# A change to a kernel

A Trainium2 kernel in raw Bass. Each change is traced through the code before it is run; then its result is given, and at the end why.

## The inputs

From the reference program:

~~~python
D_MODEL = 1024
BATCH = 1
SEQ = 256
DEPTH = 2
CHUNK = 64
N_MIXERS = 2
N_HEADS_A = 16
HEAD_DIM_A = D_MODEL // N_HEADS_A
LEFT_CHUNKS = 8
BAND = (LEFT_CHUNKS + 1) * CHUNK
REL_CLIP = 128
N_HEADS_B = 16
HEAD_DIM_B = D_MODEL // N_HEADS_B
SB_BLOCK = 128
D_FF = 2816
ALPHA = (2.0 * DEPTH) ** 0.25
BETA = (8.0 * DEPTH) ** -0.25
LN_EPS = 1e-5
N_A_LAYERS = (DEPTH + N_MIXERS - 1) // N_MIXERS
N_B_LAYERS = DEPTH // N_MIXERS
kernel_name = "hybrid_chunked_relbias_stickbreaking_macaron_deepnorm"
_drawn_inputs = setup_inputs
def setup_inputs(seed: int = 0) -> dict:
    key = jax.random.key(seed)
    ks = jax.random.split(key, 16)
    d_sc = D_MODEL ** -0.5
    f_sc = D_FF ** -0.5
    x = jax.random.normal(ks[0], (BATCH, SEQ, D_MODEL), jnp.float32)
    def qkv_weights(k, n):
        kq, kk, kv = jax.random.split(k, 3)
        wq = jax.random.normal(kq, (n, D_MODEL, D_MODEL), jnp.float32) * d_sc
        wk = jax.random.normal(kk, (n, D_MODEL, D_MODEL), jnp.float32) * d_sc
        wv = jax.random.normal(kv, (n, D_MODEL, D_MODEL), jnp.float32) * (d_sc * BETA)
        return jnp.concatenate([wq, wk, wv], axis=-1)
    w_qkv_a = qkv_weights(ks[1], N_A_LAYERS)
    w_o_a = jax.random.normal(ks[2], (N_A_LAYERS, D_MODEL, D_MODEL), jnp.float32) * (d_sc * BETA)
    rel_bias = jax.random.normal(ks[3], (2 * REL_CLIP + 1, N_HEADS_A), jnp.float32) * 0.5
    w_qkv_b = qkv_weights(ks[4], N_B_LAYERS)
    w_o_b = jax.random.normal(ks[5], (N_B_LAYERS, D_MODEL, D_MODEL), jnp.float32) * (d_sc * BETA)
    ffn_w_gate = jax.random.normal(ks[6], (DEPTH, 2, D_MODEL, D_FF), jnp.float32) * d_sc
    ffn_w_up = jax.random.normal(ks[7], (DEPTH, 2, D_MODEL, D_FF), jnp.float32) * d_sc
    ffn_w_down = jax.random.normal(ks[8], (DEPTH, 2, D_FF, D_MODEL), jnp.float32) * (f_sc * BETA)
    ln_g = 1.0 + 0.02 * jax.random.normal(ks[9], (DEPTH, 3, D_MODEL), jnp.float32)
    ln_b = 0.02 * jax.random.normal(ks[10], (DEPTH, 3, D_MODEL), jnp.float32)
    return {"x": x, "w_qkv_a": w_qkv_a, "w_o_a": w_o_a, "rel_bias": rel_bias,
            "w_qkv_b": w_qkv_b, "w_o_b": w_o_b, "ffn_w_gate": ffn_w_gate,
            "ffn_w_up": ffn_w_up, "ffn_w_down": ffn_w_down, "ln_g": ln_g, "ln_b": ln_b}
def setup_inputs(seed=0):
    import zlib
    import numpy as np
    out = dict(_drawn_inputs(seed))
    spreads = {}
    factors = {'rel_bias': 4.443}
    for name, (base, spread) in spreads.items():
        noise = np.random.default_rng([zlib.crc32(name.encode()), seed]).standard_normal(out[name].shape)
        drawn = base * np.exp(spread * noise) if base else spread * noise
        out[name] = __import__('jax').numpy.asarray(drawn.astype(out[name].dtype))
    for name, factor in factors.items():
        out[name] = (out[name] * factor).astype(out[name].dtype)
    return out
~~~

## The kernel

This version passes the check below. Parts that the changes do not touch are left out, as marked.

~~~python
from contextlib import ExitStack
import concourse.bass as bass
from concourse import mybir
F32 = mybir.dt.float32
F32R = mybir.dt.float32r
ALU = mybir.AluOpType
ACT = mybir.ActivationFunctionType
AX_X = mybir.AxisListType.X
P = 128
SEQ, D, FF, HEADS, HD = 256, 1024, 2816, 16, 64
DEPTH = 2
ROWS = SEQ // P
KD = D // P
KF = FF // P
HALF = D // 2
CHUNK_F = 256
CHUNKS = FF // CHUNK_F
CLIP = 128
ATT_CHUNK = 64
GROUP = 4
GROUPS = HEADS // GROUP
PAIRS = HEADS // 2
SCALE = HD ** -0.5
ALPHA = (2.0 * DEPTH) ** 0.25
EPS = 1e-5
MASKED = -1e30
EARLY = [(k // 4, k % 4, k % 4 + 1) for k in range(8)] + [(2, 0, 2), (2, 2, 4), (3, 0, 2), (3, 2, 4)]
WARM_UP = 7
FIRST_ROW = 2 * CHUNK_F + SEQ
TURN_BETWEEN = [(6, 0), (7, 1)]
TURN_BETWEEN_MIX = [(3, 0), (5, 1)]
HELD = 3
RAW = 4
SPLIT = 5
UNITS_FFN = 2 * CHUNKS + KF // 2
VPARTS = 2
UNITS_MIX = 2 * VPARTS + PAIRS + GROUPS
FFN_UNIT = [0, UNITS_FFN + UNITS_MIX, 2 * UNITS_FFN + UNITS_MIX, 3 * UNITS_FFN + 2 * UNITS_MIX]
MIX_UNIT = [UNITS_FFN, 3 * UNITS_FFN + UNITS_MIX]
UNITS = 4 * UNITS_FFN + 2 * UNITS_MIX
FFN_NORM = [0, 2, 3, 5]
MIX_NORM = [1, 4]
PIECES = [(0, 2), (2, 4), (4, 8)]
PARTS = len(PIECES)
QUARTER = D // 4
NORMS = 3 * DEPTH
NORM_UNIT = [MIX_UNIT[0], FFN_UNIT[1], FFN_UNIT[2], MIX_UNIT[1], FFN_UNIT[3], UNITS]
NORM_SCALE = [(2 * ALPHA, 4 * EPS), (ALPHA, EPS), (2 * ALPHA, 4 * EPS)] * DEPTH
MIX_ORDERS = [
    [("v", 0, 0), ("v", 0, 1), ("qk", 0), ("v", 1, 0), ("qk", 1), ("qk", 2), ("v", 1, 1), ("qk", 3),
     ("qk", 4), ("qk", 5), ("qk", 6), ("o", 0), ("qk", 7), ("o", 1), ("o", 2), ("o", 3)],
    [("v", 0, 0), ("v", 0, 1), ("qk", 0), ("v", 1, 0), ("qk", 1), ("v", 1, 1), ("qk", 2), ("qk", 3),
     ("qk", 4), ("qk", 5), ("o", 0), ("qk", 6), ("o", 1), ("qk", 7), ("o", 2), ("o", 3)]]
RELEASED = [("v", 0, 0), ("v", 0, 1), ("qk", 0), ("qk", 1), ("qk", 2), ("qk", 3), ("qk", 4), ("v", 1, 0),
            ("qk", 5), ("v", 1, 1), ("qk", 6), ("qk", 7), ("o", 0), ("o", 1), ("o", 2), ("o", 3)]
FILL_FIRST = [("v", 0, (0, 1, 2, 3))]
FILL = [[("v", 0, (4, 5))], [("v", 0, (6, 7))], [("v", 1, (0, 1))], [("v", 1, (2, 3))], [("v", 1, (4, 5, 6, 7))],
        [("o", 0, 0, 0)], [("o", 1, 0, 0)],
        [("o", 0, 0, 1), ("o", 0, 1, 0), ("o", 0, 1, 1), ("o", 1, 0, 1), ("o", 2, 0, 0)]]
FILL_TURNED = [("o", 2, 0, 1)]
BEFORE_PAIRS = [[("v", 0, (0, 1))], [("v", 0, (2, 3))]]
BETWEEN_QK = [[("v", 0, (4, 5, 6, 7))], [("v", 1, (2, 3, 4))], [("o", 0, 0, 0)]]
BEHIND_TURN = [[("v", 1, (0, 1))], [("v", 1, (5, 6, 7))], [("o", 1, 0, 0)]]
LAST_PAIRS = [[("o", 0, 0, 1), ("o", 0, 1, 0), ("o", 1, 0, 1), ("o", 2, 0, 0)], [("o", 2, 0, 1)], [("o", 0, 1, 1)]]
LAST_OUT = [("o", 1, 1, 0), ("o", 1, 1, 1), ("o", 2, 1, 0), ("o", 2, 1, 1), ("o", 3, 1, 0)]
V_COPIED = {1: 0, 4: 1}
FFN_SLOTS = [j % 4 for j in range(24)] + [4, 0, 1, 2, 3, 0, 4, 2, 3]
DOUBLE = (0,)
MIX_SLOTS = [[0, 1, 4, 2, 3, 0, 3, 4, 1, 0, 4, 1, 0, 2, 3, 4], [0, 1, 4, 2, 3, 0, 4, 1, 3, 4, 1, 3, 2, 0, 3, 4]]
SLOT = [slot for m in range(DEPTH) for part in (FFN_SLOTS, MIX_SLOTS[m], FFN_SLOTS) for slot in part]
assert len(SLOT) == UNITS and len(FFN_SLOTS) == UNITS_FFN
assert all(sorted(RELEASED) == sorted(order) and len(order) == UNITS_MIX for order in MIX_ORDERS)
def mix_unit(m, *unit):
    return MIX_UNIT[m] + MIX_ORDERS[m].index(unit)
def uses_done(n):
    for m, at in enumerate(MIX_UNIT):
        if at <= n < at + UNITS_MIX:
            return at + RELEASED.index(MIX_ORDERS[m][n - at]) + 1
    return n + 1
def former(n):
    return max((k for k in range(n) if SLOT[k] == SLOT[n]), default=None)
HI_EARLY = [7, 8, None, None, 12, 13, None, 16]
HI_LATE = [None, 9, 10, 11, None, 14, 15, 17]
LO_EARLY = [None, 8, None, None, 12, 13, None, 16]
LO_LATE = [7, 9, 10, 11, None, 14, 15, 17]
KEYS = 384
SPANS = [(256, 384), (0, 256)]
DIAG = 128
def build(nc, x_in, first_in, units, bias, ln_g, ln_b, table, out):
    with ExitStack() as ctx:
        def sb(name, shape, dt=F32):
            return ctx.enter_context(nc.sbuf_tensor(name, shape, dt))
        def sem(name):
            return ctx.enter_context(nc.semaphore(name))
        raw = [sb(f"raw{s}", [P, 2048]) for s in range(RAW)]
        w_hi = [sb(f"w_hi{s}", [P, 2048], F32R) for s in range(SPLIT)]
        w_lo = [sb(f"w_lo{s}", [P, 2048], F32R) for s in range(SPLIT)]
# ... lines 98 to 106 left out
        def in_hT(which, name, shape):
            size = 4 * shape[1] * shape[2]
            place[which] += size
            assert place[which] <= room[which]
            return nc.alloc_sbuf_tensor_at(name, shape, F32, offset=place[which] - size)
        first = nc.alloc_sbuf_tensor_at("first", [P, KD * FIRST_ROW], F32, offset=room[1] - 4 * KD * FIRST_ROW)
# ... lines 113 to 122 left out
        both = sb("both", [P, 2, SEQ])
# ... lines 124 to 143 left out
        psum = ctx.enter_context(nc.psum_tensor("psum", [P, 8, 512], F32))
        GU = [[psum[:, 0, :], psum[:, 1, :]], [psum[:, 2, :], psum[:, 3, :]]]
        TILE = [psum[:, 2:4, :], psum[:, 0:2, :]]
        TURN = psum[:, 4, :]
        Y = [[psum[:, 5, :], psum[:, 6, :]], [psum[:, 7, :], psum[:, 3, :]]]
        def XT(piece):
            a, b = PIECES[piece]
            return psum[:, 4 + piece, 0:(b - a) * P]
        Y_MIX = [[psum[:, 7, :], psum[:, 2, :]], [psum[:, 3, :], psum[:, 1, :]]]
        QK = psum[:, 2:4, :]
        SCORES = [psum[:, 0:2, 0:KEYS], psum[:, 5:7, 0:KEYS]]
        HEADOUTS = psum[:, 4, :].rearrange("p (k n) -> p k n", k=2)
        HEADOUT = [psum[:, 4, p * SEQ:(p + 1) * SEQ] for p in range(2)]
        def V_ACC(part, r):
            return psum[:, r if part == 0 else 7, :]
        raw_loaded = [sem(f"raw_loaded{s}") for s in range(RAW)]
        hi_done, lo_done, unit_used = sem("hi_done"), sem("lo_done"), sem("unit_used")
        early_loaded = [sem(f"early_loaded{i}") for i in range(len(EARLY))]
        first_x_loaded, half_loaded = sem("first_x_loaded"), sem("half_loaded")
        half_hi, half_lo = sem("half_hi"), sem("half_lo")
        early_hi, early_lo = sem("early_hi"), sem("early_lo")
        x_loaded = sem("x_loaded")
        norm_loaded = sem("norm_loaded")
        first_hi, first_lo = sem("first_hi"), sem("first_lo")
        xT_psum, xT_hi_done, xT_lo_done = sem("xT_psum"), sem("xT_hi_done"), sem("xT_lo_done")
        gu_done = sem("gu_done")
        small_copied, summed = sem("small_copied"), sem("summed")
# ... lines 171 to 178 left out
        qk_copied, qk_ready = sem("qk_copied"), sem("qk_ready")
# ... lines 180 to 189 left out
        def as_gu(t):
            return t.rearrange("p (k n) -> p k n", k=KD // 2) if isinstance(t, bass.AP) else as_gu(t[:])
        def as_qkv(t):
            return t[:].rearrange("p (k n) -> p k n", k=KD)
        def as_rows(t):
            return t.rearrange("p (k n) -> p k n", k=2) if isinstance(t, bass.AP) else as_rows(t[:])
        def early_part(i):
            n, a, b = EARLY[i]
            if n < 2:
                return first[:, i * FIRST_ROW:i * FIRST_ROW + 2 * CHUNK_F].rearrange("p (k n) -> p k n", k=1)
            return as_gu(raw[n])[:, a:b, :]
        def first_half(j):
            return first[:, j * CHUNK_F:(j + 1) * CHUNK_F].rearrange("p (w n) -> p w n", w=2)
        def split_half(t, j):
            block = as_gu(t)[:, 0, :].rearrange("p (w j n) -> p j w n", w=2, j=2)
            return block[:, j, :, :]
        def first_x(k):
            return first[:, k * FIRST_ROW + 2 * CHUNK_F:(k + 1) * FIRST_ROW]
        def first_block(k, a=0, b=FIRST_ROW):
            return first[:, k * FIRST_ROW + a:k * FIRST_ROW + b], first_in[k * P:(k + 1) * P, a:b]
        def loads(n):
            return n // RAW
        def steps(f, c, j):
            return c * 2 + (f * 2 * (CHUNKS - 1) + j + 1)
        def hT_count(f, c, j=1):
            return c * 2 + (f * (2 * CHUNKS - 1) + j + 1)
        def early_wait(eng, n, k, early, done):
            for i, piece in enumerate(EARLY):
                if piece[:2] == (n, k) and piece[2] < 4:
                    eng.wait_ge(early, sum(x[2] < 4 for x in EARLY[:i + 1]))
                elif piece[:2] == (n, k):
                    eng.wait_ge(done, n + 1)
        def wait_v(eng, m, part, r):
            if r == 0:
                eng.wait_ge(v_done, m * VPARTS + part + 1)
            else:
                eng.wait_ge(unit_used, uses_done(mix_unit(m, "v", part, 1)))
        @block.sync
        def _(sp):
            def slot_free(n):
                sp.wait_ge(lo_done, n - RAW + 1)
            def load_first():
                sp.dma_start(*first_block(0, 0, CHUNK_F)).then_inc(half_loaded, 16)
                for k in range(1, KD):
                    sp.dma_start(*first_block(k)).then_inc(early_loaded[k], 16)
            def load_unit(n):
                s = n % RAW
                if n >= RAW + 2:
                    slot_free(n)
                for half in range(2):
                    sp.dma_start(as_rows(raw[s])[:, half, :], as_rows(units[n - 2])[:, half, :]
                                 ).then_inc(raw_loaded[s] if n >= RAW else early_loaded[KD + 2 * (n - 2) + half], 16)
            load_first()
            for n in range(2, UNITS):
# ... lines 244 to 247 left out
            for half in range(2):
                sp.wait_ge(x_ready, before_last + 2 + half)
                cols = slice(half * HALF, (half + 1) * HALF)
                sp.dma_start(out[0, 0:P, cols], x[:, 0, cols]).then_inc(stored, 16)
            for q in range(4):
                sp.wait_ge(x_ready, before_last + PARTS + q + 1)
# ... lines 254 to 257 left out
        def _(pe):
            def unit_ready(n):
                pe.wait_ge(lo_done, n + 1)
            def transpose_x(t, r, pieces):
                for piece in pieces:
                    pe.wait_ge(x_ready, ((t - 1) * ROWS + r) * PARTS + piece + 1)
                    if r > 0:
                        pe.wait_ge(xT_lo_done, ROWS * PARTS * (t - 1) + piece + 1)
                    a, b = PIECES[piece]
                    for k in range(a, b):
                        last = pe.transpose(XT(piece)[:, (k - a) * P:(k - a + 1) * P],
                                            x[:, r, k * P:(k + 1) * P], ident[:])
                    last.then_inc(xT_psum, 1)
            def xT_ready(t, r, k):
                for piece, (a, _) in enumerate(PIECES):
                    if a == k:
                        pe.wait_ge(xT_lo_done, (ROWS * (t - 1) + r) * PARTS + piece + 1)
            def three(acc, st, mv, first, last):
                pe.matmul(acc, st[0], mv[0], start=first, stop=False)
                pe.matmul(acc, st[0], mv[1], start=False, stop=False)
                return pe.matmul(acc, st[1], mv[0], start=False, stop=last)
# ... lines 279 to 296 left out
            def turn_hidden(h_wait):
                pe.wait_ge(hidden_done, h_wait)
                for j in range(2):
                    for r in range(ROWS):
                        last = pe.transpose(TURN[:, (2 * j + r) * P:(2 * j + r + 1) * P],
                                            hidden[:, r, j * P:(j + 1) * P], ident[:])
                last.then_inc(hT_psum, 1)
# ... lines 304 to 370 left out
            def chunk_tiles(f, c, cc, n, between=None):
                tile_pair(f, c, 0, 2 * cc, n).then_inc(gu_done, 1)
                if between:
                    between()
                tile_pair(f, c, 1, 2 * cc, n).then_inc(unit_used, 1)
            def last_quarter(q, d, n, count):
                s = SLOT[n]
                cols = slice(q * QUARTER, (q + 1) * QUARTER)
                acc = Y[1][1][:, 0:QUARTER] if q == 2 else TURN[:, 0:QUARTER]
                for kk in range(2):
                    k = 2 * d + kk
                    last = three(acc, (hT_hi[:, k, P:SEQ], hT_lo[:, k, P:SEQ]),
                                 (as_rows(w_hi[s])[:, kk, cols], as_rows(w_lo[s])[:, kk, cols]),
                                 q == 3 and k == 2 * (count - HELD), k == 2 * count - 1)
                return last
            def half_block(r, half, d, n, count, ready=None, y=Y, kks=(0, 1)):
                s = SLOT[n]
                rows, cols = slice(r * P, (r + 1) * P), slice(half * HALF, (half + 1) * HALF)
                for kk in kks:
                    k = 2 * d + kk
                    if ready:
                        ready(kk)
                    last = three(y[r][half], (hT_hi[:, k, rows], hT_lo[:, k, rows]),
                                 (as_rows(w_hi[s])[:, kk, cols], as_rows(w_lo[s])[:, kk, cols]),
                                 k == 0, k == 2 * count - 1)
                return last
# ... lines 397 to 462 left out
            def qk_block(m, pp):
                n = mix_unit(m, "qk", pp)
                hi, lo = as_qkv(w_hi[SLOT[n]]), as_qkv(w_lo[SLOT[n]])
                unit_ready(n)
                if pp > 0:
                    pe.wait_ge(qk_ready, m * PAIRS + pp)
                for k in range(KD):
                    for which in range(2):
                        pe.matmul(QK[:, which, :], hi[:, k, which * P:(which + 1) * P], xT[:, k, :, :],
                                  start=k == 0, stop=False)
                    for which in range(2):
                        last = pe.matmul(QK[:, which, 0:SEQ], lo[:, k, which * P:(which + 1) * P], xT[:, k, 0, :],
                                         start=False, stop=k == KD - 1)
                last.then_inc(unit_used, 1)
            def out_half(m, g, r, half, kks=(0, 1)):
                n = mix_unit(m, "o", g)
# ... lines 479 to 484 left out
                last = half_block(r, half, g, n, GROUPS,
                                  lambda kk: pe.wait_ge(headout_lo, m * PAIRS + 2 * g + kk + 1), Y_MIX, kks)
                if kks == (0,):
                    return
                if (r, half) == (1, 1):
                    last.then_inc(unit_used, 1)
                elif g == GROUPS - 1:
                    last.then_inc(y_done, 1)
            def scores(m, pp):
                pe.wait_ge(qk_ready, m * PAIRS + pp + 1)
                if pp == 0:
                    pe.wait_ge(v_copied, m * 4 + 2)
                else:
                    pe.wait_ge(probsT_done, m * PAIRS + pp - 1)
                q, k = qkT[pp % 2][:, 0, :], qkT[pp % 2][:, 1, :]
                for r, (a, b) in reversed(list(enumerate(SPANS))):
                    for h in range(2):
                        part = slice(h * HD, (h + 1) * HD)
                        last = pe.matmul(SCORES[pp % 2][:, h, a:b], q[part, r * P:(r + 1) * P], k[part, 0:b - a],
                                         start=True, stop=True)
                last.then_inc(scores_done, 1)
            def turn_probs(m, pp):
                pe.wait_ge(probs_ready, m * PAIRS + pp + 1)
                pr = probs[pp % 2]
                for h in range(2):
                    for to, at in ((0, 2 * P), (P, 0), (2 * P, P)):
                        last = pe.transpose(SCORES[pp % 2][:, h, to:to + P], pr[:, h, at:at + P], ident[:])
                last.then_inc(probsT_psum, 1)
            def head_out(m, pp):
                pe.wait_ge(probsT_done, m * PAIRS + pp + 1)
                if m * PAIRS + pp > 0 and not (m in DOUBLE and pp in (1, 3, 5)):
                    pe.wait_ge(headout_lo, m * PAIRS + pp)
                if pp == GROUPS:
                    pe.wait_ge(v_copied, m * 4 + 4)
                for h in range(2):
                    acc = HEADOUT[pp % 2][h * HD:(h + 1) * HD, :]
                    cols = slice((2 * pp + h) * HD, (2 * pp + h + 1) * HD)
                    pe.matmul(acc, v[:, 0, cols], probsT[pp % 2][:, h, 0:2 * P], start=True, stop=False)
                    last = pe.matmul(acc[:, P:2 * P], v[:, 1, cols], probsT[pp % 2][:, h, 2 * P:3 * P],
                                     start=False, stop=True)
                last.then_inc(headout_done, 1)
            def fill(m, todo):
                if todo[0] == "v":
                    v_block(m, 1, todo[1], todo[2])
                else:
                    out_half(m, *todo[1:])
# ... lines 531 to 548 left out
            def pairs_by_two(m):
                for pp in range(2):
                    qk_block(m, pp)
                    for todo in BEFORE_PAIRS[pp]:
                        fill(m, todo)
                for pp in range(2):
                    scores(m, pp)
                for c in range(PAIRS // 2 - 1):
                    qk_block(m, 2 * c + 2)
                    for todo in BETWEEN_QK[c]:
                        fill(m, todo)
                    qk_block(m, 2 * c + 3)
                    for pp in (2 * c, 2 * c + 1):
                        turn_probs(m, pp)
                    for todo in BEHIND_TURN[c]:
                        fill(m, todo)
                    for pp in (2 * c, 2 * c + 1):
                        head_out(m, pp)
                    for pp in (2 * c + 2, 2 * c + 3):
                        scores(m, pp)
                for todo in LAST_PAIRS[0]:
                    fill(m, todo)
                turn_probs(m, PAIRS - 2)
                for todo in LAST_PAIRS[1]:
                    fill(m, todo)
                turn_probs(m, PAIRS - 1)
                head_out(m, PAIRS - 2)
                for todo in LAST_PAIRS[2]:
                    fill(m, todo)
                head_out(m, PAIRS - 1)
            def mixer_matmul(m, t, finish):
                v_block(m, 0, 0, range(KD), t, TURN_BETWEEN)
                transpose_x(t, 1, (2,))
                v_block(m, 0, 1, range(KD), t)
                (pairs_by_two if m in DOUBLE else pairs_by_one)(m)
                for kk in range(2):
                    for half in range(2):
                        out_half(m, GROUPS - 1, 0, half, kks=(kk,))
                for todo in LAST_OUT:
                    fill(m, todo)
                finish((0, 1))
                out_half(m, GROUPS - 1, 1, 1)
                finish((2,))
# ... lines 592 to 602 left out
        def _(act):
            def load_table(function):
                act.activation(unread[:], power[:], function)
            def hi_part(n, raw_slot, count, slot, before):
                act.wait_ge(raw_loaded[raw_slot], count * 32)
                if before is not None:
                    act.wait_ge(unit_used, before)
                act.activation(w_hi[slot][:], raw[raw_slot][:], ACT.Copy).then_inc(hi_done, 1)
            def hi_unit(n):
                if n < UNITS:
                    before = former(n)
                    hi_part(n, n % RAW, loads(n), SLOT[n], None if before is None else uses_done(before))
            def hi_half(j):
                act.wait_ge(half_loaded if j == 0 else early_loaded[0], 16)
                act.activation(split_half(w_hi[0], j), first_half(j),
                               ACT.Copy).then_inc(half_hi if j == 0 else early_hi, 1)
            def hi_early(i):
                n, a, b = EARLY[i]
                act.wait_ge(early_loaded[i], 16)
                act.activation(as_gu(w_hi[n])[:, a:b, :], early_part(i),
                               ACT.Copy).then_inc(early_hi if b < 4 else hi_done, 1)
            def silu_first(f, r):
                if r == 0:
                    act.wait_ge(gu_done, f * CHUNKS + 1)
                else:
                    act.wait_ge(unit_used, FFN_UNIT[f] + 2)
                act.activation(gate_act[:, r, :], GU[0][r][:, 0:CHUNK_F], ACT.Silu).then_inc(silu_done, 1)
            def hT_hi_first(f):
                act.wait_ge(hT_psum, f)
                act.activation(hT_hi[:, 0:2, :], TURN.rearrange("p (k n) -> p k n", k=2),
                               ACT.Copy).then_inc(hT_hi_done, 1)
            def small_copy(f, c, j):
                if j == 0:
                    act.wait_ge(gu_done, c + (f * CHUNKS + 1))
                else:
                    act.wait_ge(unit_used, c * 2 + (FFN_UNIT[f] + 2))
                act.activation(both[:], TILE[j][:, :, SEQ:], ACT.Copy).then_inc(small_copied, 1)
            def silu_tile(f, c, j):
                act.wait_ge(summed, steps(f, c, j))
                act.activation(gate_act[:, 0, :], both[:, 0, :], ACT.Silu).then_inc(silu_done, 1)
            def hT_hi_tile(f, c, j):
                act.wait_ge(hidden_done, c * 2 + (f * CHUNKS * ROWS + j + 1))
                act.activation(hT_hi[:, bass.ds(c * 2 + j, 1), :], hiddenT[:].rearrange("p (k n) -> p k n", k=1),
                               ACT.Copy).then_inc(hT_hi_done, 1)
            def xT_hi_part(t, r, pieces=range(PARTS)):
                for piece in pieces:
                    a, b = PIECES[piece]
                    act.wait_ge(xT_psum, (ROWS * (t - 1) + r) * PARTS + piece + 1)
                    act.activation(xT_hi[:, a:b, r * P:(r + 1) * P],
                                   XT(piece).rearrange("p (k n) -> p k n", n=P), ACT.Copy).then_inc(xT_hi_done, 1)
            def ffn_scalar(f, t):
                n0 = FFN_UNIT[f]
# ... lines 655 to 702 left out
            def copy_v(m, part, r):
                wait_v(act, m, part, r)
                act.activation(v[:, r, part * HALF:(part + 1) * HALF], V_ACC(part, r), ACT.Copy).then_inc(v_copied, 1)
            def qk_copy(m, pp):
                act.wait_ge(unit_used, uses_done(mix_unit(m, "qk", pp)))
                if m * PAIRS + pp > 0:
                    act.wait_ge(qk_ready, m * PAIRS + pp)
                act.activation(both[:], QK[:, :, SEQ:], ACT.Copy).then_inc(qk_copied, 1)
            def exps(m, pp):
                par = pp % 2
                for h in range(2):
                    for r, (a, b) in enumerate(SPANS):
                        j = 2 * h + r
                        act.wait_ge(biased_done, 4 * pp + j + 1)
                        act.activation(probs[par][:, h, a:b], probs[par][:, h, a:b], ACT.Exp,
                                       bias=neg_top[:, par, j:j + 1], scale=-1.0,
                                       accum_out=total[:, par, j:j + 1]).then_inc(exp_done, 1)
            def sigmoids(m, pp):
                act.wait_ge(scores_done, m * PAIRS + pp + 1)
                if pp >= 2:
                    act.wait_ge(probs_ready, m * PAIRS + pp - 1)
                act.activation(stick[pp % 2][:], SCORES[pp % 2], ACT.Sigmoid, scale=-SCALE).then_inc(sigmoid_done, 1)
                if pp >= 2:
                    act.wait_ge(probsT_psum, m * PAIRS + pp - 1)
                act.activation(probs[pp % 2][:], SCORES[pp % 2], ACT.Sigmoid, scale=SCALE).then_inc(sigmoid_done, 1)
            def probsT_copy(m, pp):
                act.wait_ge(probsT_psum, m * PAIRS + pp + 1)
                if m * PAIRS + pp > 1:
                    act.wait_ge(headout_done, m * PAIRS + pp - 1)
                act.activation(probsT[pp % 2][:], SCORES[pp % 2], ACT.Copy).then_inc(probsT_done, 1)
            def headout_hi_two(m, pp):
                act.wait_ge(headout_done, m * PAIRS + pp + 2)
                act.activation(hT_hi[:, pp:pp + 2, :], HEADOUTS, ACT.Copy).then_inc(headout_hi, 2)
            def headout_hi_part(m, pp):
                act.wait_ge(headout_done, m * PAIRS + pp + 1)
                act.activation(hT_hi[:, pp, :], HEADOUT[pp % 2], ACT.Copy).then_inc(headout_hi, 1)
            def weights_by_one(m, n0):
                weights = exps if m % 2 == 0 else sigmoids
# ... lines 741 to 762 left out
            def weights_by_two(m, n0):
# ... lines 764 to 798 left out
                probsT_copy(m, 5)
                hi_unit(n0 + 15)
                headout_hi_two(m, 4)
                weights(m, 6)
                weights(m, 7)
                hi_unit(n0 + 16)
                probsT_copy(m, 6)
                probsT_copy(m, 7)
                headout_hi_part(m, 6)
                headout_hi_part(m, 7)
                hi_unit(n0 + 17)
            def mixer_scalar(m, t):
                n0 = MIX_UNIT[m]
                hi_unit(n0 + 2)
                xT_hi_part(t, 1)
                copy_v(m, 0, 0)
                hi_unit(n0 + 3)
                load_table(ACT.Exp if m % 2 == 0 else ACT.Sigmoid)
                copy_v(m, 0, 1)
                (weights_by_two if m in DOUBLE else weights_by_one)(m, n0)
                load_table(ACT.Silu)
            def xT_first(piece):
                act.wait_ge(first_x_loaded if piece == 0 else early_loaded[piece], 16)
                act.activation(xT_hi[:, piece, :], first_x(piece), ACT.Copy).then_inc(first_hi, 1)
            act.dma_start(*first_block(0, 2 * CHUNK_F)).then_inc(first_x_loaded, 16)
            act.dma_start(*first_block(0, CHUNK_F, 2 * CHUNK_F)).then_inc(early_loaded[0], 16)
# ... lines 825 to 842 left out
        def _(dve):
            def lo_part(n, raw_slot, slot):
                dve.wait_ge(hi_done, n + 1)
                dve.tensor_tensor(w_lo[slot][:], raw[raw_slot][:], w_hi[slot][:], ALU.subtract).then_inc(lo_done, 1)
            def lo_unit(n):
                if n < UNITS:
                    lo_part(n, n % RAW, SLOT[n])
            def lo_half(j):
                dve.wait_ge(half_hi if j == 0 else early_hi, 1)
                dve.tensor_tensor(split_half(w_lo[0], j), first_half(j), split_half(w_hi[0], j),
                                  ALU.subtract).then_inc(half_lo if j == 0 else early_lo, 1)
            def lo_early(i):
                n, a, b = EARLY[i]
                early_wait(dve, n, a, early_hi, hi_done)
                dve.tensor_tensor(as_gu(w_lo[n])[:, a:b, :], early_part(i), as_gu(w_hi[n])[:, a:b, :],
                                  ALU.subtract).then_inc(early_lo if b < 4 else lo_done, 1)
            def hidden_rows(f, r):
                dve.wait_ge(silu_done, f * CHUNKS * ROWS + r + 1)
                dve.tensor_tensor(hidden[:, r, :], GU[0][r][:, CHUNK_F:], gate_act[:, r, :],
                                  ALU.mult).then_inc(hidden_done, 1)
            def hT_lo_first(f):
                dve.wait_ge(hT_hi_done, hT_count(f, 0))
                dve.tensor_tensor(hT_lo[:, 0:2, :], TURN.rearrange("p (k n) -> p k n", k=2),
                                  hT_hi[:, 0:2, :], ALU.subtract).then_inc(hT_lo_done, 1)
            def add_small(f, c, j):
                dve.wait_ge(small_copied, steps(f, c, j))
                dve.tensor_tensor(both[:], TILE[j][:, :, 0:SEQ], both[:], ALU.add).then_inc(summed, 1)
            def hidden_tile(f, c, j):
                dve.wait_ge(silu_done, c * 2 + (f * CHUNKS * ROWS + j + 1))
                dve.tensor_tensor(hiddenT[:], both[:, 1, :], gate_act[:, 0, :], ALU.mult).then_inc(hidden_done, 1)
            def hT_lo_tile(f, c, j):
                dve.wait_ge(hT_hi_done, hT_count(f, c, j))
                at = bass.ds(c * 2 + j, 1)
                dve.tensor_tensor(hT_lo[:, at, :], hiddenT[:].rearrange("p (k n) -> p k n", k=1), hT_hi[:, at, :],
                                  ALU.subtract).then_inc(hT_lo_done, 1)
            def xT_lo_part(t, r, pieces=range(PARTS)):
                for piece in pieces:
                    a, b = PIECES[piece]
                    dve.wait_ge(xT_hi_done, (ROWS * (t - 1) + r) * PARTS + piece + 1)
                    dst = (slice(None), slice(a, b), slice(r * P, (r + 1) * P))
                    dve.tensor_tensor(xT_lo[dst], XT(piece).rearrange("p (k n) -> p k n", n=P), xT_hi[dst],
                                      ALU.subtract).then_inc(xT_lo_done, 1)
            def norm(l, r, split_too=False):
                scale, eps = NORM_SCALE[l]
                at = ROWS * l + r
                if at == 0:
                    dve.wait_ge(x_loaded, 16)
                halves = [slice(half * HALF, (half + 1) * HALF) for half in range(2)]
                for half, cols in enumerate(halves):
                    if r == 1 and half == 1:
                        dve.wait_ge(unit_used, NORM_UNIT[l])
                    else:
                        dve.wait_ge(y_done, 3 * l + 2 * r + half + 1)
                    dve.scalar_tensor_tensor(x[:, r, cols], x[:, r, cols], scale,
                                             (Y_MIX if l in MIX_NORM else Y)[r][half],
                                             ALU.mult, ALU.add).then_inc(resid_done, 1)
                    dve.wait_ge(resid_done, 2 * at + half + 1)
                    dve.bn_stats(stats[:, half, :], x[:, r, cols]).then_inc(stats_done, 1)
                    if split_too and half == (1 if l in MIX_NORM else 0):
                        xT_lo_part(l + 1, 0, (2,))
                dve.wait_ge(stats_done, 2 * at + 2)
                dve.bn_aggr(mean_var[:], stats[:].rearrange("p a b -> p (a b)")).then_inc(mean_done, 1)
                dve.wait_ge(mean_done, at + 1)
                dve.tensor_scalar(var_eps[:], mean_var[:, 1:2], eps, None, ALU.add).then_inc(eps_done, 1)
                dve.wait_ge(norm_loaded, 32 * (l + 1))
                pieces = [slice(a * P, b * P) for a, b in PIECES]
                def gained(piece):
                    cols = pieces[piece]
                    dve.scalar_tensor_tensor(x[:, r, cols], x[:, r, cols], mean_var[:, 0:1], gain[:, cols],
                                             ALU.subtract, ALU.mult).then_inc(gained_done, 1)
                def finished(piece):
                    cols = pieces[piece]
                    if piece == 0:
                        dve.wait_ge(rstd_done, at + 1)
                    dve.wait_ge(gained_done, PARTS * at + piece + 1)
                    dve.scalar_tensor_tensor(x[:, r, cols], x[:, r, cols], rstd[:, 0:1], shift[:, cols],
                                             ALU.mult, ALU.add).then_inc(x_ready, 1)
                gained(0)
                gained(1)
                finished(0)
                finished(1)
                gained(2)
                if split_too:
                    xT_lo_part(l + 1, r, (0,))
                finished(2)
                if split_too:
                    xT_lo_part(l + 1, r, (1, 2))
            def last_norm():
# ... lines 931 to 934 left out
                for q, cols in enumerate(quarters):
# ... lines 936 to 941 left out
                    if q == 3:
                        dve.wait_ge(unit_used, NORM_UNIT[l])
                        dve.tensor_tensor(x[:, r, cols], TURN[:, 0:QUARTER], x[:, r, cols],
                                          ALU.add).then_inc(resid_done, 1)
# ... lines 946 to 951 left out
                def gained(q):
                    dve.scalar_tensor_tensor(x[:, r, quarters[q]], x[:, r, quarters[q]], mean_var[:, 0:1],
                                             gain[:, quarters[q]], ALU.subtract, ALU.mult).then_inc(gained_done, 1)
                def finished(q):
                    if q == 0:
                        dve.wait_ge(rstd_done, at + 1)
                    dve.wait_ge(gained_done, PARTS * at + q + 1)
                    dve.scalar_tensor_tensor(x[:, r, quarters[q]], x[:, r, quarters[q]], rstd[:, 0:1],
                                             shift[:, quarters[q]], ALU.mult, ALU.add).then_inc(x_ready, 1)
# ... lines 961 to 1031 left out
            def normalise(m, pp):
                par = pp % 2
                dve.wait_ge(exp_done, 4 * (pp + 1))
                dve.reciprocal(inv_total[:, par, :], total[:, par, :]).then_inc(inv_done, 1)
                dve.wait_ge(inv_done, pp + 1)
                for h in range(2):
                    for r, (a, b) in enumerate(SPANS):
                        j = 2 * h + r
                        last = dve.tensor_scalar(probs[par][:, h, a:b], probs[par][:, h, a:b],
                                                 inv_total[:, par, j:j + 1], None, ALU.mult)
                last.then_inc(probs_ready, 1)
            def sticks(m, pp, between=None):
                dve.wait_ge(masked_done, 2 * pp + 1)
                st = stick[pp % 2]
                for h in range(2):
                    dve.tensor_tensor_scan(st[:, h, ::-1], st[:, h, ::-1], restart[:, ::-1], 1.0,
                                           ALU.mult, ALU.max).then_inc(stick_done, 1)
                    if h == 0 and between:
                        between()
            def break_sticks(m, pp):
                dve.wait_ge(masked_done, 2 * pp + 2)
                dve.wait_ge(stick_done, 2 * pp + 2)
                dve.tensor_tensor(probs[pp % 2][:, :, 0:KEYS - 1], probs[pp % 2][:, :, 0:KEYS - 1],
                                  stick[pp % 2][:, :, 1:KEYS], ALU.mult).then_inc(probs_ready, 1)
            def qk_add(m, pp):
                dve.wait_ge(qk_copied, m * PAIRS + pp + 1)
                if pp >= 2:
                    dve.wait_ge(scores_done, m * PAIRS + pp - 1)
                dve.tensor_tensor(qkT[pp % 2][:], QK[:, :, 0:SEQ], both[:], ALU.add).then_inc(qk_ready, 1)
            def headout_lo_two(m, pp):
                dve.wait_ge(headout_hi, m * PAIRS + pp + 2)
                dve.tensor_tensor(hT_lo[:, pp:pp + 2, :], HEADOUTS, hT_hi[:, pp:pp + 2, :],
                                  ALU.subtract).then_inc(headout_lo, 2)
            def headout_lo_part(m, pp):
                dve.wait_ge(headout_hi, m * PAIRS + pp + 1)
                dve.tensor_tensor(hT_lo[:, pp, :], HEADOUT[pp % 2], hT_hi[:, pp, :],
                                  ALU.subtract).then_inc(headout_lo, 1)
            def pairs_by_one(m, n0):
                qk_add(m, 0)
# ... lines 1071 to 1088 left out
            def pairs_by_two(m, n0):
                if m % 2 == 0:
                    first, second = soften, normalise
                else:
                    first, second = sticks, break_sticks
                qk_add(m, 0)
                lo_unit(n0 + 5)
                qk_add(m, 1)
                lo_unit(n0 + 6)
                for c in range(PAIRS // 2):
                    a, b = 2 * c, 2 * c + 1
                    if 0 < c < PAIRS // 2 - 1:
                        headout_lo_two(m, a - 2)
                    first(m, a)
                    if c == PAIRS // 2 - 1:
                        headout_lo_two(m, a - 2)
                    if m % 2 == 0:
                        first(m, b)
                    else:
                        second(m, a)
                    if c == 0:
                        lo_unit(n0 + 7)
                    if m % 2 == 0:
                        if c == 0:
                            qk_add(m, 2)
                        second(m, a)
                        second(m, b)
                    else:
                        first(m, b, (lambda: qk_add(m, a + 2)) if b + 1 < PAIRS else None)
                        second(m, b)
                    if c == 0:
                        lo_unit(n0 + 8)
                        lo_unit(n0 + 9)
                        qk_add(m, 3)
                        lo_unit(n0 + 10)
                    if c == 1:
                        if m % 2 == 0:
                            qk_add(m, 4)
# ... lines 1127 to 1130 left out
                        if m % 2 == 0:
                            qk_add(m, 6)
                        lo_unit(n0 + 13)
                        qk_add(m, 7)
                        lo_unit(n0 + 14)
                lo_unit(n0 + 15)
                headout_lo_part(m, 6)
                lo_unit(n0 + 16)
                headout_lo_part(m, 7)
            def mixer_vector(m, t):
                n0 = MIX_UNIT[m]
                norm(t - 1, 1, split_too=True)
                for n in range(n0 + 2, n0 + (5 if m in DOUBLE else 6)):
                    lo_unit(n)
                (pairs_by_two if m in DOUBLE else pairs_by_one)(m, n0)
                norm(t, 0)
                if m in DOUBLE:
                    lo_unit(n0 + 17)
            def xT_first(piece):
                dve.wait_ge(first_hi, piece + 1)
                dve.tensor_tensor(xT_lo[:, piece, :], first_x(piece), xT_hi[:, piece, :],
                                  ALU.subtract).then_inc(first_lo, 1)
            dve.memset(hiddenT[:], 0.0).then_inc(zeroed, 1)
            for k in range(KD):
                xT_first(k)
                if k == 0:
                    lo_half(0)
# ... lines 1158 to 1170 left out
        def _(pool):
            def load_norm(l):
                for dst, src in ((gain, ln_g), (shift, ln_b)):
                    row = src[l // 3, l % 3:l % 3 + 1, :]
                    pool.dma_start(dst[:], row.to_broadcast([P, D])).then_inc(norm_loaded, 16)
            def norm(l, r):
                at = ROWS * l + r
                pool.wait_ge(eps_done, at + 1)
                pool.tensor_tensor(rstd[:], var_eps[:], power[:], ALU.pow).then_inc(rstd_done, 1)
            def load_rel(pp):
                for row, col in ((0, ATT_CHUNK), (ATT_CHUNK, 0)):
                    src = bass.AP(tensor=table.tensor, offset=2 * pp * 3 * P + 1 + row + col,
                                  ap=[[1, ATT_CHUNK], [3 * P, 2], [1, 2 * P - col]])
                    pool.dma_start(rel[pp % 2][row:row + ATT_CHUNK, :, col:], src).then_inc(rel_loaded[pp % 2], 16)
# ... lines 1185 to 1193 left out
            for p in range(2):
                pool.memset(rel[p][0:ATT_CHUNK, :, 0:ATT_CHUNK], MASKED).then_inc(const_set, 1)
            pool.wait_ge(lo_done, RAW)
            pool.dma_start(tab_row[:], bias).then_inc(tab_loaded, 16)
            pool.wait_ge(tab_loaded, 16)
            pool.tensor_scalar(tab_row[:], tab_row[:], 1 / SCALE, None, ALU.mult).then_inc(tab_scaled, 1)
            pool.wait_ge(tab_scaled, 1)
            pool.dma_start(table, tab_row[:]).then_inc(tab_stored, 16)
# ... lines 1202 to 1223 left out
def kernel(x, w_qkv_a, w_o_a, rel_bias, w_qkv_b, w_o_b, ffn_w_gate, ffn_w_up, ffn_w_down, ln_g, ln_b):
# ... lines 1225 to 1227 left out
    def gate_up(f):
        w = np.stack([ffn_w_gate[f // 2, f % 2], ffn_w_up[f // 2, f % 2]])
        w = w.reshape(2, 2, KD // 2, P, CHUNKS, CHUNK_F)
        return w.transpose(4, 1, 3, 2, 0, 5).reshape(2 * CHUNKS, P, 2048)
    def rows(w):
        return w.reshape(-1, 2, P, D).transpose(0, 2, 1, 3).reshape(-1, P, 2048)
# ... lines 1234 to 1248 left out
    def ffn(f):
        return np.concatenate([gate_up(f), rows(ffn_w_down[f // 2, f % 2])])
# ... lines 1251 to 1255 left out
    first = np.concatenate([np.concatenate([halves, gu[1:]]), xT], axis=2)
# ... lines 1257 to 1259 left out
    t = {name[3:]: nc.dram_tensor(name, a.shape, F32, kind="ExternalInput").ap() for name, a in arrays.items()}
    table = nc.dram_tensor("bias_by_distance", (HEADS, 3 * P), F32, kind="Internal").ap()
    out = nc.dram_tensor("out", (1, SEQ, D), F32, kind="ExternalOutput").ap()
# ... lines 1263 to 1265 left out
~~~

## The check

Each version is built for the chip and then run in the instruction-level simulator with its race detector on. The run must end, and the outputs must be finite and agree with the reference within bounds. A version can fail by a data race, a semaphore race, a deadlock, NaN or inf, wrong values, a read of memory that it has not written, or a refusal by the build. The simulator fills memory that was never written with NaN and refuses most reads of bytes that still belong to an earlier tile. The race detector takes semaphore waits and drains, with what follows from them, as order. Queue order serves between TensorE's matmuls and transposes, except in the row-tile case below; on another engine it does not order a compute instruction's write after an earlier compute instruction's read, whatever the distance. It also counts as data races, when nothing orders them, two engines on one PSUM bank and 32-partition quadrant, reads included; two matmuls from different row tiles of one tiling mode into one bank and quadrant; and two Pool instructions in which different Q7 cores both read or both write the same 16 partitions, the cores being counted from each operand's start partition. A wait on an engine's compute instruction covers its earlier compute instructions. Most reads of SBUF or PSUM bytes last written under another tensor's name are refused, padding included.

## Change 1, to the kernel above

~~~diff
--- before.py
+++ after.py
@@ -48,9 +48,7 @@
 NORM_SCALE = [(2 * ALPHA, 4 * EPS), (ALPHA, EPS), (2 * ALPHA, 4 * EPS)] * DEPTH
 MIX_ORDERS = [
     [("v", 0, 0), ("v", 0, 1), ("qk", 0), ("v", 1, 0), ("qk", 1), ("qk", 2), ("v", 1, 1), ("qk", 3),
-     ("qk", 4), ("qk", 5), ("qk", 6), ("o", 0), ("qk", 7), ("o", 1), ("o", 2), ("o", 3)],
-    [("v", 0, 0), ("v", 0, 1), ("qk", 0), ("v", 1, 0), ("qk", 1), ("v", 1, 1), ("qk", 2), ("qk", 3),
-     ("qk", 4), ("qk", 5), ("o", 0), ("qk", 6), ("o", 1), ("qk", 7), ("o", 2), ("o", 3)]]
+     ("qk", 4), ("qk", 5), ("qk", 6), ("o", 0), ("qk", 7), ("o", 1), ("o", 2), ("o", 3)]] * DEPTH
 RELEASED = [("v", 0, 0), ("v", 0, 1), ("qk", 0), ("qk", 1), ("qk", 2), ("qk", 3), ("qk", 4), ("v", 1, 0),
             ("qk", 5), ("v", 1, 1), ("qk", 6), ("qk", 7), ("o", 0), ("o", 1), ("o", 2), ("o", 3)]
 FILL_FIRST = [("v", 0, (0, 1, 2, 3))]
@@ -58,15 +56,17 @@
         [("o", 0, 0, 0)], [("o", 1, 0, 0)],
         [("o", 0, 0, 1), ("o", 0, 1, 0), ("o", 0, 1, 1), ("o", 1, 0, 1), ("o", 2, 0, 0)]]
 FILL_TURNED = [("o", 2, 0, 1)]
-BEFORE_PAIRS = [[("v", 0, (0, 1))], [("v", 0, (2, 3))]]
-BETWEEN_QK = [[("v", 0, (4, 5, 6, 7))], [("v", 1, (2, 3, 4))], [("o", 0, 0, 0)]]
+BEFORE_PAIRS = [[("v", 0, (0, 1, 2))], [("v", 0, (3,))]]
+BETWEEN_QK = [[[("v", 0, (4, 5, 6, 7))], [("v", 1, (2, 3, 4))], outs]
+              for outs in ([("o", 0, 0, 0), ("o", 0, 0, 1)], [("o", 0, 0, 0)])]
 BEHIND_TURN = [[("v", 1, (0, 1))], [("v", 1, (5, 6, 7))], [("o", 1, 0, 0)]]
-LAST_PAIRS = [[("o", 0, 0, 1), ("o", 0, 1, 0), ("o", 1, 0, 1), ("o", 2, 0, 0)], [("o", 2, 0, 1)], [("o", 0, 1, 1)]]
+LAST_PAIRS = [[[("o", 0, 1, 0), ("o", 1, 0, 1), ("o", 2, 0, 0)], [("o", 2, 0, 1)], [("o", 0, 1, 1)]],
+              [[("o", 0, 0, 1), ("o", 0, 1, 0), ("o", 1, 0, 1), ("o", 2, 0, 0)], [("o", 2, 0, 1)], [("o", 0, 1, 1)]]]
 LAST_OUT = [("o", 1, 1, 0), ("o", 1, 1, 1), ("o", 2, 1, 0), ("o", 2, 1, 1), ("o", 3, 1, 0)]
 V_COPIED = {1: 0, 4: 1}
 FFN_SLOTS = [j % 4 for j in range(24)] + [4, 0, 1, 2, 3, 0, 4, 2, 3]
-DOUBLE = (0,)
-MIX_SLOTS = [[0, 1, 4, 2, 3, 0, 3, 4, 1, 0, 4, 1, 0, 2, 3, 4], [0, 1, 4, 2, 3, 0, 4, 1, 3, 4, 1, 3, 2, 0, 3, 4]]
+DOUBLE = (0, 1)
+MIX_SLOTS = [[0, 1, 4, 2, 3, 0, 3, 4, 1, 0, 4, 1, 0, 2, 3, 4]] * DEPTH
 SLOT = [slot for m in range(DEPTH) for part in (FFN_SLOTS, MIX_SLOTS[m], FFN_SLOTS) for slot in part]
 assert len(SLOT) == UNITS and len(FFN_SLOTS) == UNITS_FFN
 assert all(sorted(RELEASED) == sorted(order) and len(order) == UNITS_MIX for order in MIX_ORDERS)
@@ -158,6 +158,7 @@
             return psum[:, r if part == 0 else 7, :]
         raw_loaded = [sem(f"raw_loaded{s}") for s in range(RAW)]
         hi_done, lo_done, unit_used = sem("hi_done"), sem("lo_done"), sem("unit_used")
+        late_hi = sem("late_hi")
         early_loaded = [sem(f"early_loaded{i}") for i in range(len(EARLY))]
         first_x_loaded, half_loaded = sem("first_x_loaded"), sem("half_loaded")
         half_hi, half_lo = sem("half_hi"), sem("half_lo")
@@ -555,7 +556,7 @@
                     scores(m, pp)
                 for c in range(PAIRS // 2 - 1):
                     qk_block(m, 2 * c + 2)
-                    for todo in BETWEEN_QK[c]:
+                    for todo in BETWEEN_QK[m][c]:
                         fill(m, todo)
                     qk_block(m, 2 * c + 3)
                     for pp in (2 * c, 2 * c + 1):
@@ -566,14 +567,14 @@
                         head_out(m, pp)
                     for pp in (2 * c + 2, 2 * c + 3):
                         scores(m, pp)
-                for todo in LAST_PAIRS[0]:
+                for todo in LAST_PAIRS[m][0]:
                     fill(m, todo)
                 turn_probs(m, PAIRS - 2)
-                for todo in LAST_PAIRS[1]:
+                for todo in LAST_PAIRS[m][1]:
                     fill(m, todo)
                 turn_probs(m, PAIRS - 1)
                 head_out(m, PAIRS - 2)
-                for todo in LAST_PAIRS[2]:
+                for todo in LAST_PAIRS[m][2]:
                     fill(m, todo)
                 head_out(m, PAIRS - 1)
             def mixer_matmul(m, t, finish):
@@ -616,6 +617,14 @@
                 act.wait_ge(half_loaded if j == 0 else early_loaded[0], 16)
                 act.activation(split_half(w_hi[0], j), first_half(j),
                                ACT.Copy).then_inc(half_hi if j == 0 else early_hi, 1)
+            def hi_late(m, n, half):
+                s = SLOT[n]
+                cols = slice(half * D, (half + 1) * D)
+                if half == 0:
+                    act.wait_ge(raw_loaded[n % RAW], loads(n) * 32)
+                    act.wait_ge(unit_used, uses_done(former(n)))
+                act.activation(w_hi[s][:, cols], raw[n % RAW][:, cols],
+                               ACT.Copy).then_inc(late_hi if half == 0 else hi_done, 1)
             def hi_early(i):
                 n, a, b = EARLY[i]
                 act.wait_ge(early_loaded[i], 16)
@@ -805,8 +814,9 @@
                 probsT_copy(m, 6)
                 probsT_copy(m, 7)
                 headout_hi_part(m, 6)
+                hi_late(m, n0 + 17, 0)
                 headout_hi_part(m, 7)
-                hi_unit(n0 + 17)
+                hi_late(m, n0 + 17, 1)
             def mixer_scalar(m, t):
                 n0 = MIX_UNIT[m]
                 hi_unit(n0 + 2)
@@ -851,6 +861,16 @@
                 dve.wait_ge(half_hi if j == 0 else early_hi, 1)
                 dve.tensor_tensor(split_half(w_lo[0], j), first_half(j), split_half(w_hi[0], j),
                                   ALU.subtract).then_inc(half_lo if j == 0 else early_lo, 1)
+            def lo_late(m, n, half):
+                s = SLOT[n]
+                cols = slice(half * D, (half + 1) * D)
+                if half == 0:
+                    dve.wait_ge(late_hi, m + 1)
+                else:
+                    dve.wait_ge(hi_done, n + 1)
+                last = dve.tensor_tensor(w_lo[s][:, cols], raw[n % RAW][:, cols], w_hi[s][:, cols], ALU.subtract)
+                if half == 1:
+                    last.then_inc(lo_done, 1)
             def lo_early(i):
                 n, a, b = EARLY[i]
                 early_wait(dve, n, a, early_hi, hi_done)
@@ -1097,16 +1117,20 @@
                 lo_unit(n0 + 6)
                 for c in range(PAIRS // 2):
                     a, b = 2 * c, 2 * c + 1
-                    if 0 < c < PAIRS // 2 - 1:
+                    if 0 < c < PAIRS // 2 - 1 + m:
                         headout_lo_two(m, a - 2)
+                    if c == 0 and m % 2 == 1:
+                        lo_unit(n0 + 7)
                     first(m, a)
-                    if c == PAIRS // 2 - 1:
+                    if c == 0 and m % 2 == 1:
+                        qk_add(m, 2)
+                    if m == 0 and c == PAIRS // 2 - 1:
                         headout_lo_two(m, a - 2)
                     if m % 2 == 0:
                         first(m, b)
                     else:
                         second(m, a)
-                    if c == 0:
+                    if c == 0 and m % 2 == 0:
                         lo_unit(n0 + 7)
                     if m % 2 == 0:
                         if c == 0:
@@ -1114,7 +1138,7 @@
                         second(m, a)
                         second(m, b)
                     else:
-                        first(m, b, (lambda: qk_add(m, a + 2)) if b + 1 < PAIRS else None)
+                        first(m, b, (lambda: qk_add(m, a + 2)) if 0 < c and b + 1 < PAIRS else None)
                         second(m, b)
                     if c == 0:
                         lo_unit(n0 + 8)
@@ -1137,6 +1161,7 @@
                 headout_lo_part(m, 6)
                 lo_unit(n0 + 16)
                 headout_lo_part(m, 7)
+                lo_late(m, n0 + 17, 0)
             def mixer_vector(m, t):
                 n0 = MIX_UNIT[m]
                 norm(t - 1, 1, split_too=True)
@@ -1145,7 +1170,7 @@
                 (pairs_by_two if m in DOUBLE else pairs_by_one)(m, n0)
                 norm(t, 0)
                 if m in DOUBLE:
-                    lo_unit(n0 + 17)
+                    lo_late(m, n0 + 17, 1)
             def xT_first(piece):
                 dve.wait_ge(first_hi, piece + 1)
                 dve.tensor_tensor(xT_lo[:, piece, :], first_x(piece), xT_hi[:, piece, :],
~~~

### Trace

1. The hunks in order.
- `MIX_ORDERS` gives mixer 1 the unit order of mixer 0.
- `BEFORE_PAIRS` splits k 0..3 as (0,1,2) and (3,).
- `BETWEEN_QK` becomes per mixer. For m=0 the third entry is `("o", 0, 0, 0), ("o", 0, 0, 1)`, for m=1 only the former.
- `LAST_PAIRS` becomes per mixer. m=0 loses `("o", 0, 0, 1)` there.
- `DOUBLE = (0, 1)` and `MIX_SLOTS` give mixer 1 the paired schedule.
- A semaphore `late_hi` is new.
- PE indexes the lists with `[m]`.
- `hi_late` and `lo_late` split unit n0+17 in two 1024-column halves of `raw`, `w_hi`, `w_lo`.
- DVE `pairs_by_two` moves `lo_unit(n0 + 7)`, `qk_add(m, 2)` and `headout_lo_two` for m=1.

2. Orders and slots. For m=1, does RELEASED still fit the PE order? The released order is qk4, v(1,0), qk5, v(1,1), qk6. On PE in `pairs_by_two`, c=1 runs qk_block(4), `("v", 1, (2, 3, 4))`, qk_block(5), then `("v", 1, (5, 6, 7))` behind the turn. Taking unit ("v",1,0) as k 0..3, it ends between qk4 and qk5, and ("v",1,1) ends before qk6. That fits. The body of v_block is left out, so the half split is read from the lists. The slots follow those of m=0, relative to each mixer's base.

3. `BEFORE_PAIRS`: k=0..2 behind qk0 and k=3 behind qk1 still cover 0..3 in order, and unit ("v",1,0) at index 3 precedes qk1 at index 4. No unit is needed before its place in the load order.

4. `hi_late` for n = n0+17. Its FFN slot is 1, and `former` finds index 11 of MIX_SLOTS, which is ("o",0). `uses_done` gives base + 13. That unit is released by `("o", 0, 1, 1)` in the last list, after head_out(6) and before head_out(7). ACT waits for it behind `headout_hi_part(m, 6)`. head_out(7) needs `headout_lo` of pair 6, which DVE gets from the hi part already issued. Thus no cycle is seen here. `hi_done` rises only at half 1.

5. `lo_late`: half 0 waits `late_hi` m+1, half 1 waits `hi_done` n+1, and only half 1 raises `lo_done`. Both halves are on DVE, and a wait on the later one covers the former. The raw slot is reloaded on `lo_done`, so both reads end first. The columns 0..1023 and 1024..2047 are disjoint and cover the unit.

6. DVE for m=1, c=0: lo_unit(n0+7), sticks(0), qk_add(2), break_sticks(0), sticks(1), break_sticks(1). Can lo_unit(n0+7) stall for ever? It waits on ACT's hi_unit. Printed `sigmoids` for pp 0 and 1 wait on scores only, not on DVE's sticks. ACT's exact order in weights_by_two is partly left out, so no cycle can be shown. qk_add(2) waits `scores_done` 9, raised by scores(1,0), issued on PE before qk_block(2). Then c=1 and c=2 pass the lambda for pairs 4 and 6; the guard `0 < c` prevents a second qk_add(2).

7. `headout_lo_two` for m=1 at c=3 now stands before sticks(6) and waits `headout_hi` 14. head_out(4) and head_out(5) stand on PE before scores(6), so their result needs nothing from sticks(6). head_out(1,1), (1,3), (1,5) skip the wait, but the even partner just before waits for both earlier parts.

8. The moved output block in m=0. Which bank does `("o", 0, 0, 1)` write? `fill` calls `out_half(m, 0, 0, 1)`, so r=0 and half=1. The accumulator is `y[r][half]` with `Y_MIX = [[psum[:, 7, :], psum[:, 2, :]], ...]`, that is bank 2. And `QK = psum[:, 2:4, :]`: bank 2 is also the q bank of every qk_block.

9. Where does it now run? For c=2, PE issues qk_block(6), then `("o", 0, 0, 0)` into bank 7, then `("o", 0, 0, 1)` into bank 2, then qk_block(7). Before the change this block stood in `LAST_PAIRS[0]`, after scores(6) and scores(7), and scores(7) waits `qk_ready` 8. So the move drops the order behind both qk_add(6) and qk_add(7).

10. Does anything printed hold the write until qk_add(6) has read bank 2? The printed wait in out_half is `headout_lo` at 1 and 2. These come from `headout_lo_two(m, 0)`, which DVE runs at the start of c=1. qk_add(6) stands at the end of DVE's c=2, after normalise(5). Its `QK[:, :, 0:SEQ]` read, and ACT's `QK[:, :, SEQ:]` read in qk_copy(6), come after qk_block(6) raises `unit_used`. PE does not wait for either: the next `qk_ready` wait, to 7, is inside qk_block(7), after the output block. Lines 479 to 484 of out_half are left out and may hold further waits.

11. The consequence. The matmuls for r=0, half=1 start with `k == 0`, over 128 rows of bank 2, while ACT and DVE still have to read pair 6's q there. The reads are on other engines and no printed semaphore orders them against the write, on all four quadrants. The Trainium skill's PSUM page says that two engines on one bank and quadrant at once raise a collision error, reads included.

12. Could an unseen wait save it? If it waited for `qk_ready` 7, qk_block(7) would still follow and write `QK[:, 0, :]`, bank 2, with `start=k == 0`. On a chip that overwrites group 0's partial sum; group 1's and later blocks would add onto q of pair 7, giving wrong values. If it waited for `qk_ready` 8, qk_add(7) would need qk_block(7), queued behind it on PE: a deadlock. No wait placed in out_half makes this position sound.

13. m=1 keeps `("o", 0, 0, 1)` in its `LAST_PAIRS[1][0]`, behind scores(7), so the error touches mixer 0 only. `("o", 0, 0, 0)` goes to bank 7, clear of QK, at the same place as before.

14. Weighing. The late split, slots and paired mixer 1 show no fault in printed lines. Mixer 0's early output block into bank 2 is faulty on every schedule. From the printed waits the first thing to be met is the unordered PE write against ACT's and DVE's reads of QK for pair 6; wrong values follow from it, and a deadlock only with an unseen `qk_ready` wait. Forecast: a data race on PSUM bank 2.

Verdict before the run: it fails with a data race (chance of passing: 4 in 100).

### Result

The version failed with a data race.

~~~text
PsumBankConflict: PSUM bank conflict (core 0): Activation READ(psum) and the earlier PE WRITE(psum) both use PSUM bank 2, partitions 0-31, and nothing orders them: the earlier instruction is PE instruction #1387 and engine Activation is only synchronized with PE instructions through #1375.
Prior Instruction I-1738 :  PE Matmult out=[dt.float32@psum_set+1024:[[4096, 128], [1, 512]]] in=[dt.float32r@w_hi1_set+1536:[[2048, 128], [1, 512]], dt.float32r@hT_lo_set+256:[[5632, 128], [1, 128]]] start_tensor_calc=False stop_tensor_calc=False tile_size=(128, 128) tile_position=(0, 0) 
Current Instruction I-5050 : ACT Activation wait:S[qk_ready]>=6 out=[dt.float32@both_set:[[512, 128], [1, 512]]] in=[dt.float32@psum_set+1280:[[4096, 128], [512, 2], [1, 256]], 0, 1, 0] func=ActivationFunctionType.Copy  update:S[qk_copied]++1
~~~

## Trying a fix

Steps 8 to 11 found it: PE #1387 is the twelfth matmul behind #1375, ending `("o", 0, 0, 1)` in bank 2, and `qk_ready` 6 marks `qk_copy(0, 6)`. By step 12, only placement behind `qk_add(0, 7)` serves, so the block returns to `LAST_PAIRS`.

~~~diff
--- before.py
+++ after.py
@@ -59,7 +59,7 @@
 BEFORE_PAIRS = [[("v", 0, (0, 1, 2))], [("v", 0, (3,))]]
 BETWEEN_QK = [[[("v", 0, (4, 5, 6, 7))], [("v", 1, (2, 3, 4))], outs]
-              for outs in ([("o", 0, 0, 0), ("o", 0, 0, 1)], [("o", 0, 0, 0)])]
+              for outs in ([("o", 0, 0, 0)],) * DEPTH]
 BEHIND_TURN = [[("v", 1, (0, 1))], [("v", 1, (5, 6, 7))], [("o", 1, 0, 0)]]
-LAST_PAIRS = [[[("o", 0, 1, 0), ("o", 1, 0, 1), ("o", 2, 0, 0)], [("o", 2, 0, 1)], [("o", 0, 1, 1)]],
+LAST_PAIRS = [[[("o", 0, 0, 1), ("o", 0, 1, 0), ("o", 1, 0, 1), ("o", 2, 0, 0)], [("o", 2, 0, 1)], [("o", 0, 1, 1)]],
               [[("o", 0, 0, 1), ("o", 0, 1, 0), ("o", 1, 0, 1), ("o", 2, 0, 0)], [("o", 2, 0, 1)], [("o", 0, 1, 1)]]]
 LAST_OUT = [("o", 1, 1, 0), ("o", 1, 1, 1), ("o", 2, 1, 0), ("o", 2, 1, 1), ("o", 3, 1, 0)]
~~~

In `LAST_PAIRS[0]` the block follows `scores(0, 7)`, whose wait for `qk_ready` 8 covers both engines' last reads of `QK`; between the last two qk blocks only bank 7 is written. Every output block still runs once, with the same release order. The remaining risk is a hidden fault in mixer 1's paired schedule, whose ACT order is partly left out, or in the split of unit n0+17. Their printed waits hold, so passing is likely. Chance of passing: 86 in 100.

The patched version passed the check.

The run confirms that the moved block was the only fault the check finds in this version; no run tested the late split or the paired mixer 1 alone, and the patched version was not run on a chip. The patch cures the fault with an order that was already there. It gives up mixer 0's earlier output block, so both mixers now use the same lists.

## Why change 1 failed

The rule: an accumulator may be opened in a shared PSUM bank only once the other engines' reads of what it overwrites are ordered ahead of it, with their other accesses in the quadrants that it writes ordered before or after its matmuls, and it keeps its sum only if no other matmul overwrites its columns before the sum is taken or clears their written-bits before its own last matmul. Before the change, scores(7) and its `qk_ready` wait stood ahead of the block.

A chip is not safe either (not run): the skill's PSUM page gives a PE write and an ACT read in one bank and quadrant at the same time as a hardware error with wrong data.

The trace in hindsight. Steps 8 to 10 decided it, and they hold. Step 10's place for qk_add(6) rests on left-out lines of the DVE's `pairs_by_two`, and steps 2 and 6 lean on v_block and weights_by_two. The failing run settles the doubt over out_half's left-out lines: nothing there ordered the pair. Step 12's wrong values on a chip follow from printed code, but the run reported only the race; its deadlock was only conditional. The patched version has neither, since no qk_block of mixer 0 follows the block. It passes with the late split, the shared unit order and the paired mixer 1, in which steps 2 to 7 saw no fault.

To carry over. When an output block is moved earlier among matmuls that share PSUM, look up its accumulator's bank and check that every pending read by another engine of what it overwrites is ordered ahead of it, that the other engines' other accesses in the quadrants it writes are ordered before or after it, and that no other matmul overwrites its columns before the sum is taken or clears their written-bits before its own last matmul; here `Y_MIX[0][1]` lay in QK's bank 2, with one more qk_block to come.
